# Hybrid trunk kernel: the side work of the gate phase (LRU inputs and gates, MLA scores, GLA norm of the last pair) is moved to other chunk slots on PE, ScalarE and VectorE

A Trainium2 kernel in raw Bass, reviewed for correctness before it was run.

## The reference

~~~python
import jax, jax.numpy as jnp
from jax import lax
import numpy as np
D_MODEL = 4096
BATCH = 1
SEQ = 256
DEPTH = 2
MIX_WIDTH = D_MODEL
BRANCH = MIX_WIDTH // 4
S5_GROUP = 16
S5_GROUPS = BRANCH // S5_GROUP
S5_STATE = 64
S5_DT_MIN = 1e-3
S5_DT_MAX = 1e-1
MLA_NOPE = 128
MLA_ROPE = 64
MLA_V = 128
MLA_HEADS = BRANCH // MLA_V
MLA_Q_RANK = D_MODEL * 3 // 16
MLA_KV_RANK = D_MODEL // 8
ROPE_THETA = 10000.0
Q_BLOCK = 128
NEG_INF = -1e30
GLA_HEADS = 4
GLA_DV = BRANCH // GLA_HEADS
GLA_DK = GLA_DV // 2
GLA_GATE_RANK = 16
GLA_TAU = 16.0
GLA_CHUNK = 64
LRU_BLOCKS = 8
LRU_BLOCK_W = BRANCH // LRU_BLOCKS
LRU_CONV = 4
LRU_C = 8.0
NORM_EPS = 1e-6
IN_SIZES = (BRANCH, BRANCH,
            MLA_Q_RANK, MLA_KV_RANK, MLA_ROPE, BRANCH,
            GLA_HEADS * GLA_DK, GLA_HEADS * GLA_DK, BRANCH,
            GLA_GATE_RANK, BRANCH,
            BRANCH, BRANCH)
IN_COLS = 7 * BRANCH + MLA_Q_RANK + MLA_KV_RANK + MLA_ROPE + 2 * GLA_HEADS * GLA_DK + GLA_GATE_RANK
kernel_name = "hybrid_s5_mla_gla_rglru_parallel_heads"
def rms_norm(x, g):
    x32 = x.astype(jnp.float32)
    y = x32 * lax.rsqrt(jnp.mean(x32 * x32, axis=-1, keepdims=True) + NORM_EPS)
    return (y * g.astype(jnp.float32)).astype(x.dtype)
def split_cols(z):
    idx = np.cumsum(IN_SIZES)[:-1].tolist()
    return jnp.split(z, idx, axis=-1)
def linear_scan(a, b):
    def combine(left, right):
        a_l, b_l = left
        a_r, b_r = right
        return a_l * a_r, a_r * b_l + b_r
    _, h = lax.associative_scan(combine, (a, b), axis=1)
    return h
def s5_mixer(u, lam_re, lam_im, b_re, b_im, c_re, c_im, d, log_dt, w_glu, b_glu):
    bsz, seq, _ = u.shape
    f32 = jnp.float32
    lam = lax.complex(lam_re.astype(f32), lam_im.astype(f32))
    dt = jnp.exp(log_dt.astype(f32))[:, None]
    lam_bar = jnp.exp(lam * dt)
    b_c = lax.complex(b_re.astype(f32), b_im.astype(f32))
    b_bar = ((lam_bar - 1.0) / lam)[..., None] * b_c
    c_c = lax.complex(c_re.astype(f32), c_im.astype(f32))
    ug = u.astype(f32).reshape(bsz, seq, S5_GROUPS, S5_GROUP)
    bu = jnp.einsum('blgh,gph->blgp', ug.astype(jnp.complex64), b_bar)
    state = linear_scan(jnp.broadcast_to(lam_bar, bu.shape), bu)
    y = jnp.einsum('blgp,ghp->blgh', state, c_c).real + d.astype(f32) * ug
    y = jax.nn.gelu(y.reshape(bsz, seq, BRANCH))
    y = y * jax.nn.sigmoid(y @ w_glu.astype(f32) + b_glu.astype(f32))
    return y.astype(u.dtype)
def rope(x, positions):
    half = MLA_ROPE // 2
    inv_freq = 1.0 / (ROPE_THETA ** (jnp.arange(half, dtype=jnp.float32) / half))
    ang = positions.astype(jnp.float32)[..., None] * inv_freq
    cos = jnp.cos(ang)[:, :, None, :]
    sin = jnp.sin(ang)[:, :, None, :]
    x32 = x.astype(jnp.float32)
    x1, x2 = x32[..., :half], x32[..., half:]
    return jnp.concatenate([x1 * cos - x2 * sin, x2 * cos + x1 * sin], axis=-1).astype(x.dtype)
def mla_mixer(c_q, c_kv, k_rope, positions, q_norm_g, kv_norm_g, w_uq, w_uk, w_uv):
    bsz, seq, _ = c_q.shape
    dqk = MLA_NOPE + MLA_ROPE
    q = (rms_norm(c_q, q_norm_g) @ w_uq).reshape(bsz, seq, MLA_HEADS, dqk)
    q = jnp.concatenate([q[..., :MLA_NOPE], rope(q[..., MLA_NOPE:], positions)], axis=-1)
    c = rms_norm(c_kv, kv_norm_g)
    k_nope = (c @ w_uk).reshape(bsz, seq, MLA_HEADS, MLA_NOPE)
    v = (c @ w_uv).reshape(bsz, seq, MLA_HEADS, MLA_V)
    k_r = rope(k_rope[:, :, None, :], positions)
    k = jnp.concatenate([k_nope, jnp.broadcast_to(k_r, (bsz, seq, MLA_HEADS, MLA_ROPE))], axis=-1)
    scale = dqk ** -0.5
    n_blk = seq // Q_BLOCK
    q_blocks = q.reshape(bsz, n_blk, Q_BLOCK, MLA_HEADS, dqk).transpose(1, 0, 2, 3, 4)
    key_idx = jnp.arange(seq)
    def attend(args):
        q_blk, blk = args
        s = jnp.einsum('bqhd,bkhd->bhqk', q_blk, k).astype(jnp.float32) * scale
        q_idx = blk * Q_BLOCK + jnp.arange(Q_BLOCK)
        s = jnp.where(key_idx[None, :] <= q_idx[:, None], s, NEG_INF)
        p = jax.nn.softmax(s, axis=-1).astype(v.dtype)
        return jnp.einsum('bhqk,bkhd->bqhd', p, v)
    o = lax.map(attend, (q_blocks, jnp.arange(n_blk)))
    return o.transpose(1, 0, 2, 3, 4).reshape(bsz, seq, MLA_HEADS * MLA_V)
def gla_mixer(q, k, v, g_lr, w_g2, b_g, out_g):
    bsz, seq, _ = q.shape
    n_ch = seq // GLA_CHUNK
    f32 = jnp.float32
    def chunks(t, dim):
        return t.astype(f32).reshape(bsz, n_ch, GLA_CHUNK, GLA_HEADS, dim).transpose(0, 3, 1, 2, 4)
    log_a = jax.nn.log_sigmoid(g_lr.astype(f32) @ w_g2.astype(f32) + b_g.astype(f32)) / GLA_TAU
    qc = chunks(q, GLA_DK) * GLA_DK ** -0.5
    kc = chunks(k, GLA_DK)
    vc = chunks(v, GLA_DV)
    cum = jnp.cumsum(chunks(log_a, GLA_DK), axis=3)
    q_dec = qc * jnp.exp(cum)
    k_inv = kc * jnp.exp(-cum)
    causal = jnp.tril(jnp.ones((GLA_CHUNK, GLA_CHUNK), dtype=bool))
    att = jnp.where(causal, jnp.einsum('bhncd,bhnsd->bhncs', q_dec, k_inv), 0.0)
    o = jnp.einsum('bhncs,bhnsv->bhncv', att, vc)
    total = cum[:, :, :, -1:, :]
    kv = jnp.einsum('bhncd,bhncv->bhndv', kc * jnp.exp(total - cum), vc)
    decay = jnp.exp(total[:, :, :, 0, :])
    def step(s, inp):
        dec, kv_n = inp
        return dec[..., None] * s + kv_n, s
    s0 = jnp.zeros((bsz, GLA_HEADS, GLA_DK, GLA_DV), f32)
    _, s_prev = lax.scan(step, s0, (jnp.moveaxis(decay, 2, 0), jnp.moveaxis(kv, 2, 0)))
    o = o + jnp.einsum('bhncd,bhndv->bhncv', q_dec, jnp.moveaxis(s_prev, 0, 2))
    o = o.transpose(0, 2, 3, 1, 4).reshape(bsz, seq, GLA_HEADS, GLA_DV)
    o = rms_norm(o, out_g.reshape(GLA_HEADS, GLA_DV))
    return o.reshape(bsz, seq, BRANCH).astype(q.dtype)
def rglru_mixer(x, conv_w, conv_b, w_a, b_a, w_x, b_x, lam):
    bsz, seq, _ = x.shape
    f32 = jnp.float32
    xc = lax.conv_general_dilated(
        x, conv_w.reshape(LRU_CONV, 1, BRANCH).astype(x.dtype), window_strides=(1,),
        padding=((LRU_CONV - 1, 0),), dimension_numbers=('NWC', 'WIO', 'NWC'),
        feature_group_count=BRANCH) + conv_b
    xb = xc.astype(f32).reshape(bsz, seq, LRU_BLOCKS, LRU_BLOCK_W)
    r = jax.nn.sigmoid(jnp.einsum('blhi,hij->blhj', xb, w_a.astype(f32))
                       + b_a.astype(f32).reshape(LRU_BLOCKS, LRU_BLOCK_W))
    i = jax.nn.sigmoid(jnp.einsum('blhi,hij->blhj', xb, w_x.astype(f32))
                       + b_x.astype(f32).reshape(LRU_BLOCKS, LRU_BLOCK_W))
    log_a = -LRU_C * r * jax.nn.softplus(-lam.astype(f32).reshape(LRU_BLOCKS, LRU_BLOCK_W))
    gated = jnp.sqrt(-jnp.expm1(2.0 * log_a)) * (i * xb)
    h = linear_scan(jnp.exp(log_a), gated)
    return h.reshape(bsz, seq, BRANCH).astype(x.dtype)
def setup_inputs(seed: int = 0) -> dict:
    key = jax.random.key(seed)
    ks = iter(jax.random.split(key, 48))
    f32 = jnp.float32
    L = DEPTH
    def nrm(shape, scale):
        return jax.random.normal(next(ks), shape, f32) * scale
    def gain(shape):
        return 1.0 + nrm(shape, 0.02)
    x = nrm((BATCH, SEQ, D_MODEL), 1.0)
    offset = jax.random.randint(next(ks), (BATCH, 1), 0, 4096, dtype=jnp.int32)
    positions = offset + jnp.arange(SEQ, dtype=jnp.int32)[None, :]
    norm_g = gain((L, D_MODEL))
    w_in = nrm((L, D_MODEL, IN_COLS), D_MODEL ** -0.5)
    n_idx = jnp.arange(S5_STATE, dtype=f32)
    s5_lambda_re = -0.5 + nrm((L, S5_GROUPS, S5_STATE), 0.01)
    s5_lambda_im = jnp.pi * n_idx + nrm((L, S5_GROUPS, S5_STATE), 0.01)
    s5_b_re = nrm((L, S5_GROUPS, S5_STATE, S5_GROUP), (2 * S5_GROUP) ** -0.5)
    s5_b_im = nrm((L, S5_GROUPS, S5_STATE, S5_GROUP), (2 * S5_GROUP) ** -0.5)
    s5_c_re = nrm((L, S5_GROUPS, S5_GROUP, S5_STATE), (2 * S5_STATE) ** -0.5)
    s5_c_im = nrm((L, S5_GROUPS, S5_GROUP, S5_STATE), (2 * S5_STATE) ** -0.5)
    s5_d = nrm((L, S5_GROUPS, S5_GROUP), 1.0)
    s5_log_dt = jax.random.uniform(next(ks), (L, S5_GROUPS), f32,
                                   float(np.log(S5_DT_MIN)), float(np.log(S5_DT_MAX)))
    s5_w_glu = nrm((L, BRANCH, BRANCH), BRANCH ** -0.5)
    s5_b_glu = nrm((L, BRANCH), 0.01)
    s5_out_g = gain((L, BRANCH))
    mla_q_norm_g = gain((L, MLA_Q_RANK))
    mla_kv_norm_g = gain((L, MLA_KV_RANK))
    mla_w_uq = nrm((L, MLA_Q_RANK, MLA_HEADS * (MLA_NOPE + MLA_ROPE)), MLA_Q_RANK ** -0.5)
    mla_w_uk = nrm((L, MLA_KV_RANK, MLA_HEADS * MLA_NOPE), MLA_KV_RANK ** -0.5)
    mla_w_uv = nrm((L, MLA_KV_RANK, MLA_HEADS * MLA_V), MLA_KV_RANK ** -0.5)
    mla_out_g = gain((L, BRANCH))
    gla_w_gate = nrm((L, GLA_GATE_RANK, GLA_HEADS * GLA_DK), GLA_GATE_RANK ** -0.5)
    gla_b_gate = nrm((L, GLA_HEADS * GLA_DK), 0.1)
    gla_out_g = gain((L, BRANCH))
    lru_conv_w = nrm((L, LRU_CONV, BRANCH), LRU_CONV ** -0.5)
    lru_conv_b = nrm((L, BRANCH), 0.01)
    lru_w_a = nrm((L, LRU_BLOCKS, LRU_BLOCK_W, LRU_BLOCK_W), LRU_BLOCK_W ** -0.5)
    lru_b_a = nrm((L, BRANCH), 0.01)
    lru_w_x = nrm((L, LRU_BLOCKS, LRU_BLOCK_W, LRU_BLOCK_W), LRU_BLOCK_W ** -0.5)
    lru_b_x = nrm((L, BRANCH), 0.01)
    a0 = jax.random.uniform(next(ks), (L, BRANCH), f32, 0.9, 0.999)
    p0 = a0 ** (1.0 / LRU_C)
    lru_lambda = jnp.log(p0) - jnp.log1p(-p0)
    lru_out_g = gain((L, BRANCH))
    w_out = nrm((L, MIX_WIDTH, D_MODEL), MIX_WIDTH ** -0.5)
    final_g = gain((D_MODEL,))
    return {"x": x, "positions": positions, "norm_g": norm_g, "w_in": w_in,
            "s5_lambda_re": s5_lambda_re, "s5_lambda_im": s5_lambda_im,
            "s5_b_re": s5_b_re, "s5_b_im": s5_b_im, "s5_c_re": s5_c_re, "s5_c_im": s5_c_im,
            "s5_d": s5_d, "s5_log_dt": s5_log_dt, "s5_w_glu": s5_w_glu, "s5_b_glu": s5_b_glu,
            "s5_out_g": s5_out_g, "mla_q_norm_g": mla_q_norm_g, "mla_kv_norm_g": mla_kv_norm_g,
            "mla_w_uq": mla_w_uq, "mla_w_uk": mla_w_uk, "mla_w_uv": mla_w_uv, "mla_out_g": mla_out_g,
            "gla_w_gate": gla_w_gate, "gla_b_gate": gla_b_gate, "gla_out_g": gla_out_g,
            "lru_conv_w": lru_conv_w, "lru_conv_b": lru_conv_b, "lru_w_a": lru_w_a, "lru_b_a": lru_b_a,
            "lru_w_x": lru_w_x, "lru_b_x": lru_b_x, "lru_lambda": lru_lambda, "lru_out_g": lru_out_g,
            "w_out": w_out, "final_g": final_g}
def reference(x, positions, norm_g, w_in, s5_lambda_re, s5_lambda_im, s5_b_re, s5_b_im,
              s5_c_re, s5_c_im, s5_d, s5_log_dt, s5_w_glu, s5_b_glu, s5_out_g,
              mla_q_norm_g, mla_kv_norm_g, mla_w_uq, mla_w_uk, mla_w_uv, mla_out_g,
              gla_w_gate, gla_b_gate, gla_out_g, lru_conv_w, lru_conv_b, lru_w_a, lru_b_a,
              lru_w_x, lru_b_x, lru_lambda, lru_out_g, w_out, final_g):
    for l in range(DEPTH):
        h = rms_norm(x, norm_g[l])
        z = h @ w_in[l]
        (s5_u, s5_gate, mla_cq, mla_ckv, mla_kr, mla_gate, gla_q, gla_k, gla_v,
         gla_glr, gla_gate, lru_u, lru_gate) = split_cols(z)
        y_s5 = rms_norm(s5_mixer(s5_u, s5_lambda_re[l], s5_lambda_im[l], s5_b_re[l], s5_b_im[l],
                                 s5_c_re[l], s5_c_im[l], s5_d[l], s5_log_dt[l], s5_w_glu[l],
                                 s5_b_glu[l]), s5_out_g[l]) * jax.nn.silu(s5_gate)
        y_mla = rms_norm(mla_mixer(mla_cq, mla_ckv, mla_kr, positions, mla_q_norm_g[l],
                                   mla_kv_norm_g[l], mla_w_uq[l], mla_w_uk[l], mla_w_uv[l]),
                         mla_out_g[l]) * jax.nn.silu(mla_gate)
        y_gla = gla_mixer(gla_q, gla_k, gla_v, gla_glr, gla_w_gate[l], gla_b_gate[l],
                          gla_out_g[l]) * jax.nn.silu(gla_gate)
        y_lru = rms_norm(rglru_mixer(lru_u, lru_conv_w[l], lru_conv_b[l], lru_w_a[l], lru_b_a[l],
                                     lru_w_x[l], lru_b_x[l], lru_lambda[l]),
                         lru_out_g[l]) * jax.nn.silu(lru_gate)
        y = jnp.concatenate([y_s5, y_mla, y_gla, y_lru], axis=-1)
        x = x + y @ w_out[l]
    return rms_norm(x, final_g)
_drawn_inputs = setup_inputs
def setup_inputs(seed=0):
    import zlib
    import numpy as np
    out = dict(_drawn_inputs(seed))
    spreads = {}
    factors = {'s5_lambda_re': 8.0,
     's5_lambda_im': 2.699,
     's5_b_re': 3.827,
     's5_b_im': 3.781,
     's5_c_re': 3.872,
     's5_c_im': 3.802,
     's5_log_dt': 2.727,
     's5_b_glu': 8.0,
     's5_out_g': 7.333,
     'mla_q_norm_g': 8.0,
     'mla_kv_norm_g': 5.829,
     'mla_out_g': 7.434,
     'gla_b_gate': 3.59,
     'gla_out_g': 7.608,
     'lru_b_a': 8.0,
     'lru_b_x': 8.0,
     'lru_out_g': 7.476,
     'final_g': 2.814}
    for name, (base, spread) in spreads.items():
        noise = np.random.default_rng([zlib.crc32(name.encode()), seed]).standard_normal(out[name].shape)
        drawn = base * np.exp(spread * noise) if base else spread * noise
        out[name] = __import__('jax').numpy.asarray(drawn.astype(out[name].dtype))
    for name, factor in factors.items():
        out[name] = (out[name] * factor).astype(out[name].dtype)
    return out
~~~

## The kernel before

This version passed the check below.

Parts that the change does not touch are left out, as marked.

~~~python
import numpy as np
import concourse.bass as bass
from concourse import mybir
from contextlib import ExitStack
P = 128
L = 2
T = 256
D = 4096
KT = D // P
BR = D // 4
G8 = BR // P
QR, KVR, ROPE = D * 3 // 16, D // 8, 64
CQ, CKV = QR // P, KVR // P
CC = 256
CH_HALF = KT // 2
CH_PAIR = 2 * CH_HALF
CH_GLU = 4
N_PRE, N_MID = 0, 9 * CH_PAIR
N_GATE = N_MID + 2 * CH_PAIR + 4 * CH_GLU + 40
N_OUT = N_GATE + G8 * CH_PAIR
N_LAYER = N_OUT + 8 * CH_PAIR
H_PRE, H_MID, H_GATE = 0, 18, 40
H_OUT = H_GATE + 2 * G8
H_LAYER = H_OUT + 16
C_LAYER = 6
MID_GLU = 3 * CH_HALF
MID_V3 = MID_GLU + 4 * CH_GLU
MID_QKV = MID_V3 + CH_HALF
MID_END = MID_QKV + 40
def _head_parts():
    parts, pads, c = [], [], MID_QKV
    for kind, count, chunks in (("k", 4, 2), ("v", 4, 2), ("r", 2, 3), ("q", 4, 3)):
        for i in range(count):
            parts.append((kind, i, c, chunks))
            c += chunks
            if kind != "r" and i % 2 == 1:
                pads.append(c)
                c += 1
    assert c == MID_END
    return parts, pads
PARTS, PADS = _head_parts()
MID_ROPE = PARTS[8][2]
PART_SLOT = (0, 1, 2, 3, 4, 5, 6, 7, 8, 11, 14, 15, 16, 17)
TURN_SLOT = {(0, 0): 9, (0, 1): 10, (1, 0): 12, (1, 1): 13}
def _stores(slot):
    return sum(1 for u in range(slot % 3, slot, 3) if u not in (8, 11))
PART_AT = {c + n: (p, kind, i, n, chunks) for p, (kind, i, c, chunks) in enumerate(PARTS) for n in range(chunks)}
Y_LAST = {5: 0, 8: 1, 11: 2, 14: 3, 21: 4, 22: 5}
Y_OUT = {p - 6: p for p in range(6, 16)}
RAW, W2, LOOK = 8, 4, 3
Z_S5, Z_KG, Z_YMLA, Z_QK, Z_LRU, NZ = 0, 10, 11, 12, 20, 36
Z_LATENT = (8, 9, 28, 29, 30, 31, 32, 33, 34, 35)
(C_CONV, C_CONVB, C_BA, C_BX, C_LAM, C_LRUG, C_MLAG, C_GLAG, C_GLAB, C_S5G, C_S5D) = (0, 4, 5, 6, 7, 8, 9, 10, 11,
                                                                                         12, 13)
NPG_IN = 14
C_F0, C_SR, C_NSI, C_R, C_SP2, C_HBA, C_HBX, C_NSP4, NPG = 14, 18, 22, 26, 30, 31, 32, 33, 34
K_PERM1, K_PERM2, K_ID, K_AMASK, K_GMASK, K_CMASK, K_IOTA, K_HEAD, NK = 0, 128, 256, 384, 640, 768, 1024, 1280, 1536
S_NORM, S_QG, S_KVG, S_BGLU, S_FG, S_INVF, NS = 0, 32, 38, 42, 50, 82, 83
EPS = 1e-6
MAGIC = 12582912.0
TWO_PI = 6.283185
SCALE = float(128 + ROPE) ** -0.5
TAU = 16.0
HEAVY = 1.0e30
def trunk(nc, w, x, pos, const, small, pg_in, s5raw, mixw_d, s5w_d, wg2_d, out):
    F, R, I = mybir.dt.float32, mybir.dt.float32r, mybir.dt.int32
    ACT, ALU, AX = mybir.ActivationFunctionType, mybir.AluOpType, mybir.AxisListType
    ctx = ExitStack()
    with ctx:
        def sb(name, shape, dt=F):
            return ctx.enter_context(nc.sbuf_tensor(name, shape, dt))
        def sem(name):
            return ctx.enter_context(nc.semaphore(name))
        xres = nc.dram_tensor("xres", (P, KT, T), F).ap()
        heads = nc.dram_tensor("heads", (L * G8, P, 4, T), F).ap()
        hb = sb("hb", [P, KT, 2, T], R)
        raw = sb("raw", [P, RAW, 2, CC])
        w2 = sb("w2", [P, W2, 2, 2, CC], R)
        zb = sb("zb", [P, NZ, T])
        vb = sb("vb", [P, G8, 2, P])
        gl = sb("gl", [P, G8, 2, T], R)
        half_lo = sb("half_lo", [P, 2, T])
        gate = sb("gate", [P, 2, 2, T])
        kc = sb("kc", [P, NK])
        sm_all = sb("sm_all", [P, L, NS])
        sm = sb("sm", [P, NS])
        pg_all = sb("pg_all", [P, L, G8, NPG_IN])
        pgl = sb("pgl", [P, G8, NPG])
# ... lines 89 to 137 left out
        LATENTS = ((32, gl[:, 0:2]), (34, gl[:, 2:4]), (8, gl[:, 4:6]), (28, gl[:, 6:8]), (30, lx[:, 0:2]))
        STORES = (6, 6, 4)
# ... lines 140 to 142 left out
        ps = ctx.enter_context(nc.psum_tensor("ps", [P, 8, 512], F))
        B_BU, B_Y, B_A, B_B = 4, 5, 6, 7
        BANKS_BU = (B_BU, B_B, B_A, B_Y)
# ... lines 146 to 157 left out
        squares_made, sx_ready, x_ready = sem("squares_made"), sem("sx_ready"), sem("x_ready")
        hf_ready, h_hi_ready, h_ready = sem("hf_ready"), sem("h_hi_ready"), sem("h_ready")
        cols_ready, rms_ready, rcol_ready, rstd_ready = (sem("cols_ready"), sem("rms_ready"), sem("rcol_ready"),
                                                         sem("rstd_ready"))
# ... lines 162 to 248 left out
        def _(pe):
# ... lines 250 to 319 left out
            with pe.Fori(0, L) as l:
                n_l, h_l, c_l = l * N_LAYER, l * H_LAYER, l * C_LAYER
                pe.wait_ge(sx_ready, l + 1)
                pe.wait_ge(last_squared, l + 1)
                columns([(sx, ssq[:, 0, :], ssq[:, 1, :])], B_Y)
                spread([ps[:, B_BU, 0:T]], c_l + 1)
                for c in range(CH_PAIR):
                    if c % CH_HALF == 0:
# ... lines 328 to 331 left out
                def pre_pair(i, steps, one=False):
                    n0, h0 = n_l + i * CH_PAIR, h_l + i * 2
                    for c in range(CH_PAIR):
                        if c % CH_HALF == 0:
                            pe.wait_ge(acc_read, h0 + (c // CH_HALF + 1))
                        chunk(n0, c, c // CH_HALF, tiles=(0,) if one and c >= CH_HALF else (0, 1))
                        if c in steps:
                            steps[c]()
# ... lines 340 to 361 left out
                steps.update({21: k_turn, 24: k_sum, 34: lambda: s5_out(l * G8 + 7, h_l + H_MID + 2), 46: latent_columns,
                              50: lambda: spread([ps[:, B_B, 0:T], ps[:, B_B, T:]], c_l + 2), 70: glu_columns,
                              74: lambda: spread([ps[:, B_BU, 0:T]], c_l + 3)})
                def head_turn(i):
                    pe.wait_ge(acc_read, h_l + (H_MID + 8 + 8 + i + 3))
# ... lines 367 to 402 left out
                def gate_pair(g, last=False):
                    it = l * G8 + g
                    n0, h0 = n_l + N_GATE + g * CH_PAIR, h_l + H_GATE + g * 2
                    def lru_gates():
                        pe.wait_ge(xc_ready, it + 1)
                        pe.wait_ge(mix_loaded, it * 16 + 16)
                        pe.wait_ge(st_ready, it + 1)
                        mm(ps[:, B_B, 0:T], mixw[:, 0, :], xc[:, :], start=True, stop=True)
                        mm(ps[:, B_B, T:], mixw[:, 1, :], xc[:, :], start=True, stop=True).then_inc(ri_ready, 1)
                    def mla_scores():
                        pe.wait_ge(hd_loaded, it * 16 + 16)
                        pe.wait_ge(rotated, l * 4 + 5)
# ... lines 415 to 425 left out
                    def mla_out():
# ... lines 427 to 429 left out
                        mm(ps[:, B_A, P:T], hd[:, 3, P:T], probt[:, 2, :], start=False, stop=True).then_inc(o_ready, 1)
                    def gla_gate():
                        pe.wait_ge(wg2_loaded, it * 16 + 16)
                        pe.wait_ge(lru_act, it + 2)
                        mm(ps[:, B_B, 0:T], wg2[64:80, :], kg[64:80, :], start=True, stop=True).then_inc(la_ready, 1)
                    def gla_scores():
                        pe.wait_ge(qk_ready, it + 1)
                        pe.wait_ge(ym_ready, it + 2)
                        for b in range(2):
                            mm(ps[:, B_A, P * b:P * b + P], ki[:, P * b:P * b + P], qd[:, P * b:P * b + P],
                               start=True, stop=True)
                        for b in range(2):
                            last = nc.tensor.transpose(ps[:, B_A, T + P * b:T + P * b + P], ke[:, P * b:P * b + P],
                                                       kc[:, K_ID:K_ID + P])
                        last.then_inc(att_ready, 1)
                    def gla_states():
                        pe.wait_ge(ket_copied, it + 1)
                        pe.wait_ge(cum_ready, it + 1)
                        pe.wait_ge(vs_ready, it + 1)
                        if last:
                            pe.wait_ge(hf_ready, l * 32 + (16 + 5 + 1))
                        mm(ps[:, B_B, 0:P], probt[0:64, 0, :], vs[0:64, 0, :], start=True, stop=True)
                        mm(ps[:, B_Y, 0:P], probt[64:128, 0, :], vs[64:128, 0, :], start=True, stop=True)
                        mm(ps[:, B_B, 2 * P:3 * P], probt[0:64, 1, :], vs[0:64, 1, :], start=True,
                           stop=True).then_inc(kvs_ready, 1)
                    def gla_out():
                        pe.wait_ge(att_masked, it + 1)
                        pe.wait_ge(st_ready, it + 2)
                        for b in range(2):
                            mm(ps[:, B_A, P * b:P * b + P], vs[:, b, :], attm[:, b, :], start=True, stop=True)
                            for c in (1,) if b == 0 else (2, 3):
                                r = slice(64 * c, 64 * c + 64)
                                last = mm(ps[:, B_A, r], st[:, c - 1, :], qd[:, r], start=False, stop=True,
                                          skip_group_check=True)
                        last.then_inc(og_ready, 1)
                    def gla_columns():
                        pe.wait_ge(yg_squared, l * G8 + 6)
                        pe.wait_ge(st_ready, it + 1)
                        columns([(ssq[:, i, :],) for i in (2, 3, 4)], B_B)
                    def gla_spread():
                        pe.wait_ge(hf_ready, l * 32 + (16 + 1))
                        spread([ps[:, B_BU, T:], ps[:, B_Y, 0:T], ps[:, B_Y, T:]], c_l + 4)
                    def lru_mla_columns():
                        pe.wait_ge(yl_squared, it + 1)
                        pe.wait_ge(ym_squared, it + 1)
                        pe.wait_ge(st_ready, it + 2)
                        columns([(ssq[:, 0, :],), (ssq[:, 1, :],)], B_B)
                    steps = {5: [lru_gates], 6: [mla_scores], 9: [gla_gate],
                             17: [mla_turn], 20: [mla_out], 22: [gla_scores], 25: [gla_states],
                             29: [gla_out]}
                    if last:
                        steps[0] = [gla_columns]
                        steps[7] = [gla_spread]
                        steps[28] = [lru_mla_columns]
                        steps[31] = [lambda: spread([ps[:, B_B, 0:T], ps[:, B_B, T:]], c_l + 5)]
                    for c in range(CH_PAIR):
                        if c % CH_HALF == 0:
                            pe.wait_ge(acc_read, h0 + (c // CH_HALF + 1))
                        chunk(n0, c, c // CH_HALF)
                        for step in steps.get(c, ()):
                            step()
                with pe.Fori(0, G8 - 1) as g:
                    gate_pair(g)
                gate_pair(G8 - 1, last=True)
                for c in range(CH_PAIR):
                    if c % CH_HALF == 0:
                        pe.wait_ge(acc_read, h_l + (H_OUT + c // CH_HALF + 1))
                    if c < CH_HALF:
                        pe.wait_ge(h_ready, l * 32 + (16 + c + 1))
                    chunk(n_l + N_OUT, c, c // CH_HALF, src=gl if c % CH_HALF < 4 else hb)
                    if c == 1:
                        pe.wait_ge(yg_squared, l * G8 + G8)
                        pe.wait_ge(yg_ready, l * G8 + (G8 + 1))
                        columns([(ssq[:, 5, :],)], B_A)
                    if c == 5:
                        spread([ps[:, B_A, 0:T]], c_l + 6)
                with pe.Fori(1, 8) as i:
                    n0, h0 = n_l + N_OUT + i * CH_PAIR, h_l + H_OUT + i * 2
                    for c in range(CH_PAIR):
                        if c % CH_HALF == 0:
                            pe.wait_ge(acc_read, h0 + (c // CH_HALF + 1))
                        chunk(n0, c, c // CH_HALF, src=gl if c % CH_HALF < 4 else hb)
            pe.wait_ge(sx_ready, L + 1)
            pe.wait_ge(last_squared, L + 1)
            columns([(sx, ssq[:, 0, :], ssq[:, 1, :])], B_Y)
            spread([ps[:, B_BU, 0:T]], C_LAYER * L + 1)
        @block.scalar
        def _(act):
            own = Own(act, act_own)
            A = nc.scalar.activation
            EPS1, EPS4, HALF_PI, ONE = cst[:, 0:1], cst[:, 1:2], cst[:, 2:3], cst[:, 3:4]
            def hi(n0, c, count=1):
                s, d = (c + LOOK) % RAW, (c + LOOK) % W2
# ... lines 523 to 532 left out
            def split_hi(k, count, dst=hb):
                act.wait_ge(hf_ready, count)
                A(dst[:, 2 * k:2 * k + 2, 0, :], hf[k % 3][:, :, :], ACT.Copy).then_inc(h_hi_ready, 1)
            for i in range(8):
# ... lines 537 to 580 left out
            with act.Fori(0, L) as l:
                n_l, h_l, c_l = l * N_LAYER, l * H_LAYER, l * C_LAYER
                rms(c_l + 1, 2, D, EPS1)
                split_hi(0, l * 32 + 1)
                split_hi(1, l * 32 + 2)
# ... lines 586 to 591 left out
                def pre_pair(i, steps, one=False):
                    n0, h0 = n_l + i * CH_PAIR, h_l + i * 2
                    for c in range(CH_PAIR):
# ... lines 595 to 597 left out
                        if c % CH_HALF == CH_HALF - 1:
                            evac(h0 + c // CH_HALF, c // CH_HALF, n0 + (c + 1), 1 if one and c >= CH_HALF else 2)
                def lam_exponent():
                    act.wait_ge(lam_ready, l + 1)
# ... lines 602 to 622 left out
                def latent_root():
                    act.wait_ge(cols_ready, c_l + 2)
                    A(ncol[:, 0:2], ps[:, B_Y, 0:2], ACT.Sqrt, bias=EPS1, scale=1.0 / QR)
                    A(ncol[:, 2:4], ps[:, B_Y, 2:4], ACT.Sqrt, bias=EPS1, scale=1.0 / KVR).then_inc(rms_ready, 1)
# ... lines 627 to 665 left out
                steps[47] = [latent_root]
                steps[72] = [lambda: rms(c_l + 3, 2, BR, EPS4)]
                for n, at in enumerate((65, 66, 67, 69, 73)):
                    steps[at] = steps.get(at, []) + [lambda n=n: lat_hi(n)]
                for p, (kind, i, c, chunks) in enumerate(PARTS):
                    steps[c + chunks - 1] = steps.get(c + chunks - 1, []) + [lambda p=p: part_evac(p)]
                    if kind != "r" and c + chunks < MID_END:
                        steps[c + chunks] = steps.get(c + chunks, []) + [lambda p=p: store_part(p)]
                for i, at in enumerate((MID_ROPE + 7, MID_ROPE + 10)):
                    steps[at] = steps.get(at, []) + [lambda i=i: store_rotated(i, 0), lambda i=i: store_rotated(i, 1)]
                for c in range(MID_END):
# ... lines 677 to 681 left out
                    for step in steps.get(c, ()):
                        step()
                    if c % CH_HALF == CH_HALF - 1 and (c < MID_GLU or MID_V3 <= c < MID_QKV):
                        h = H_MID + (c // CH_HALF if c < MID_GLU else 7)
                        evac(h_l + h, h % 2, n_l + (N_MID + c + 1))
# ... lines 687 to 695 left out
                def gate_pair(g, last=False):
                    it = l * G8 + g
                    n0, h0 = n_l + N_GATE + g * CH_PAIR, h_l + H_GATE + g * 2
                    def silu_set():
                        nc.scalar.preload_act_table_set("silu_and_others")
                    def lru_tanh():
                        act.wait_ge(ri_ready, it + 1)
                        act.wait_ge(yl_ready, it + 1)
# ... lines 704 to 707 left out
                        own.do(A(tw[:, :], trti[:, 0, :], ACT.Tanh, bias=pg[:, C_SP2:C_SP2 + 1],
                                 scale=pg[:, C_SP2:C_SP2 + 1]))
                    def lru_root():
                        own.wait()
                        own.do(A(sq[:, :], tw[:, :], ACT.Sqrt))
# ... lines 713 to 734 left out
                    def exp_set():
                        nc.scalar.preload_act_table_set("natural_log_exp_and_others")
                    def gla_gate():
                        act.wait_ge(la_ready, it + 1)
                        A(ga[:, :], ps[:, B_B, 0:T], ACT.Abs, bias=pg[:, C_GLAB:C_GLAB + 1]).then_inc(la_abs, 1)
# ... lines 740 to 743 left out
                        A(gb[:, :], gb[:, :], ACT.Ln, bias=ONE).then_inc(la_act, 1)
                    def gla_decays():
                        act.wait_ge(cum_ready, it + 1)
                        own.do(A(ep[:, :], cum[:, :], ACT.Exp, scale=1.0 / TAU))
                        own.do(A(ga[:, :], cum[:, :], ACT.Exp, scale=-1.0 / TAU))
                    def gla_rest(chunks):
                        for c in chunks:
                            r = slice(64 * c, 64 * c + 64)
                            last = A(gb[:, r], cum[:, r], ACT.Exp, bias=tot[:, c:c + 1], scale=-1.0 / TAU)
                            if c < 3:
                                own.do(last)
                            else:
                                last.then_inc(gla_exp, 1)
                    def gla_turn():
                        act.wait_ge(att_ready, it + 1)
                        A(probt[:, 0:2, :].rearrange("p a t -> p (a t)"), ps[:, B_A, T:], ACT.Copy).then_inc(ket_copied, 1)
                    def gla_out():
                        act.wait_ge(og_ready, it + 1)
                        act.wait_ge(iter_done, it + 1)
                        A(yg[:, :], ps[:, B_A, 0:T], ACT.Copy).then_inc(yg_ready, 1)
                    def next_mix():
                        act.wait_ge(ri_ready, it + 1)
                        act.wait_ge(la_ready, it + 1)
                        act.dma_start(mixw[:, :, :], mixw_d[it + 1]).then_inc(mix_loaded, 16)
                        act.dma_start(wg2[64:80, :], wg2_d[it + 1]).then_inc(wg2_loaded, 16)
                    def inputs():
                        act.wait_ge(iter_done, it + 1)
                        act.wait_ge(pg_ready, it + 1)
                        A(xc[:, :], zb[:, g + Z_LRU, :], ACT.Identity, bias=pg[:, C_CONVB:C_CONVB + 1],
                          scale=pg[:, C_CONV + 3:C_CONV + 4]).then_inc(xc_begun, 1)
                    def first_gates():
                        evac(h0, 0, n0 + CH_HALF)
                    def first_silu():
                        act.wait_ge(acc_read, h0 + 3)
                        A(gate[:, 0, :, :], gate[:, 0, :, :], ACT.Silu).then_inc(silu_ready, 1)
                    def second_gates():
                        evac(h0 + 1, 1, n0 + CH_PAIR)
                    def second_silu():
                        act.wait_ge(acc_read, h0 + 4)
                        A(gate[:, 1, :, :], gate[:, 1, :, :], ACT.Silu).then_inc(silu_ready, 1)
                    steps = {0: [inputs], 5: [lru_tanh],
                             9: [lru_root], 10: [exp_set, gla_gate], 11: [lru_exp, gla_ln], 12: [mla_exp],
                             14: [gla_decays], 15: [lambda: gla_rest((0, 1))], 16: [lambda: gla_rest((2, 3))],
                             17: [silu_set], 18: [mla_turn], 19: [first_gates], 20: [first_silu], 21: [mla_out],
                             22: [] if last else [head_load], 23: [gla_turn], 26: [next_mix], 30: [gla_out]}
                    def gla_root():
                        act.wait_ge(cols_ready, c_l + 4)
                        A(ncol[:, 0:6], ps[:, B_B, 0:6], ACT.Sqrt, bias=EPS1, scale=1.0 / (BR // 4)).then_inc(rms_ready, 1)
                    if last:
                        steps[1] = [gla_root, silu_set]
                        for at, p in Y_LAST.items():
                            steps[at + 1] = steps.get(at + 1, []) + [lambda p=p: split_y(p)]
                        steps[29] = [lambda: rms(c_l + 5, 4, BR, EPS1, B_B), silu_set]
                    for c in range(CH_PAIR):
                        if c > 0:
                            hi(n0, c)
                        for step in steps.get(c, ()):
                            step()
                    if not last:
                        second_gates()
                        hi(n0, CH_PAIR)
                        second_silu()
                    own.restart()
                    return second_gates, second_silu
                nc.scalar.preload_act_table_set("silu_and_others")
                hi(n_l + N_GATE, 0)
                with act.Fori(0, G8 - 1) as g:
                    gate_pair(g)
                second_gates, second_silu = gate_pair(G8 - 1, last=True)
                def old_x(h, k):
                    act.dma_start(gate[:, h, :, :], xres[:, k, :]).then_inc(xold_loaded[h], 16)
                def out_evac(i, h):
                    evac(h_l + H_OUT + (i * 2 + h), h, n_l + N_OUT + (i * CH_PAIR + CH_HALF * (h + 1)))
                def out_store(i, h, more):
                    act.wait_ge(outx, l * 16 + (i * 2 + (h + 1)))
                    act.dma_start(xres[:, bass.ds(i * 4 + 2 * h, 2), :], zb[:, bass.ds(i * 4 + 2 * h, 2), :]).then_inc(x_stored, 16)
                    if more:
                        old_x(h, bass.ds(i * 4 + (4 + 2 * h), 2))
                for c in range(CH_PAIR):
                    hi(n_l + N_OUT, c)
                    if c == 0:
                        second_gates()
                    if c == 1:
                        second_silu()
                    if c == 2:
                        rms(c_l + 6, 2, BR // 4, EPS1, B_A)
                    if c == 6:
                        act.wait_ge(x_saved, 64)
                        act.wait_ge(x_stored, 16 * (16 * l + 1))
                        act.wait_ge(iter_done, l * G8 + (G8 + 1))
# ... lines 834 to 862 left out
        def _(dve):
            own = Own(dve, dve_own)
            V = nc.vector
# ... lines 866 to 870 left out
            def evac(h0, half, dst, tiles=2):
                dve.wait_ge(lo_copied, h0 + 1)
                V.tensor_tensor(dst, half_lo[:, 0:tiles, :], ps[:, 2 * half:2 * half + tiles, T:],
                                ALU.add).then_inc(acc_read, 1)
            def reciprocals(count, cols):
                dve.wait_ge(rms_ready, count)
                V.reciprocal(rcol[:, 0:cols], ncol[:, 0:cols]).then_inc(rcol_ready, 1)
            def h_mul(c, n):
                if c >= 3:
                    dve.wait_ge(h_ready, n + (c - 2))
                for q in range(2):
                    k = 2 * c + q
                    last = V.scalar_tensor_tensor(out=hf[c % 3][:, q, :], in0=zb[:, k, :], scalar=sm[:, k:k + 1],
                                                  in1=ps[:, B_BU, 0:T], op0=ALU.mult, op1=ALU.mult)
                last.then_inc(hf_ready, 1)
            def y_mul(p, n):
                if p >= 3:
# ... lines 888 to 901 left out
                V.tensor_tensor(hf[p % 3][:, :, :], src, r.unsqueeze(1).to_broadcast([P, 2, T]),
                                ALU.mult).then_inc(hf_ready, 1)
            bu = [ps[:, b, :].rearrange("p (a t) -> p a t", a=2) for b in BANKS_BU]
            def s5_rotate(it, j):
# ... lines 906 to 983 left out
            with dve.Fori(0, L) as l:
                n_l, h_l, c_l = l * N_LAYER, l * H_LAYER, l * C_LAYER
                def lru_abs():
                    dve.wait_ge(small_loaded, 32)
# ... lines 988 to 1072 left out
                def latent(k):
                    if k == CQ:
                        dve.wait_ge(rstd_ready, c_l + 2)
                    r = ps[:, B_B, 0:T] if k < CQ else ps[:, B_B, T:]
                    V.scalar_tensor_tensor(out=zb[:, Z_LATENT[k], :], in0=zb[:, Z_LATENT[k], :],
                                           scalar=sm[:, S_QG + k:S_QG + k + 1], in1=r, op0=ALU.mult,
                                           op1=ALU.mult).then_inc(latents_ready, 1)
                own.chain(V.tensor_copy(sm[:, :], sm_all[:, l, :]))
                reciprocals(c_l + 1, 2)
                dve.wait_ge(rstd_ready, c_l + 1)
                for c in range(3):
                    h_mul(c, l * 32)
# ... lines 1085 to 1134 left out
                for q in range(4):
                    steps[37 + 2 * q] = [lambda q=q: gelu_lo(q)]
                steps[48] = [lambda: reciprocals(c_l + 2, 4)]
                for n, k in enumerate((6, 7, 8, 9, 0, 1, 2, 3, 4, 5)):
                    steps[53 + 2 * n] = [lambda k=k: latent(k)]
# ... lines 1140 to 1160 left out
                for m in range(4):
                    steps[52 + 4 * m] = [lambda m=m: glu_evac(m)]
                    steps[54 + 4 * m] = [lambda m=m: glu_mul(m)]
                steps[73] = steps.get(73, []) + [lambda: reciprocals(c_l + 3, 2)]
                for c in range(MID_END):
                    if c + LOOK not in PADS:
                        lo(n_l + N_MID, c, 2 if c + LOOK - 1 in PADS else 1)
                    for step in steps.get(c, ()):
                        step()
                    if c % CH_HALF == CH_HALF - 1 and (c < MID_GLU or MID_V3 <= c < MID_QKV):
                        v = c // CH_HALF if c < MID_GLU else 3
                        h = H_MID + (v if c < MID_GLU else 7)
                        evac(h_l + h, h % 2, vb[:, 2 * v:2 * v + 2, :, :].rearrange("p g t d -> p t g d"))
                own.restart()
                def gate_pair(g, last=False):
                    it = l * G8 + g
                    n0, h0 = n_l + N_GATE + g * CH_PAIR, h_l + H_GATE + g * 2
                    def conv(d):
                        if d == 1:
                            dve.wait_ge(xc_begun, it + 1)
# ... lines 1181 to 1241 left out
                        own.pause()
                        m = kc[:, K_GMASK:K_GMASK + P].bitcast(I).unsqueeze(1).to_broadcast([P, 2, P])
                        V.copy_predicated(attm[:, :, :], m, ps[:, B_A, 0:T].rearrange("p (b s) -> p b s", b=2))\
                            .then_inc(att_masked, 1)
                    def gla_state():
                        dve.wait_ge(kvs_ready, it + 1)
                        own.do(V.tensor_copy(st[:, 0, :], ps[:, B_B, 0:P]))
                    def gla_state2():
                        own.wait()
                        for c in (1, 2):
                            last = V.scalar_tensor_tensor(out=st[:, c, :], in0=st[:, c - 1, :],
                                                          scalar=ep[:, 64 * c + 63:64 * c + 64],
                                                          in1=ps[:, B_Y, 0:P] if c == 1 else ps[:, B_B, 2 * P:3 * P],
                                                          op0=ALU.mult, op1=ALU.add)
                            if c == 1:
                                own.chain(last)
                        last.then_inc(st_ready, 1)
                    def first_gates():
                        evac(h0, 0, gate[:, 0, :, :])
                    def gated(dst, y, c_gain, gt):
                        own.do(V.scalar_tensor_tensor(out=dst, in0=y[:, :], scalar=pg[:, c_gain:c_gain + 1], in1=gt,
                                                      op0=ALU.mult, op1=ALU.mult))
                    def lru_gated():
                        dve.wait_ge(silu_ready, it * 2 + 1)
                        dve.wait_ge(yl_squared, it + 1)
                        gated(zb[:, g + Z_LRU, :], yl, C_LRUG, gate[:, 0, 0, :])
                    def mla_gated():
                        dve.wait_ge(ym_squared, it + 1)
                        gated(zb[:, g + Z_YMLA, :], ym, C_MLAG, gate[:, 0, 1, :])
                    def second_gates():
                        evac(h0 + 1, 1, gate[:, 1, :, :])
                    def second_gated():
                        dve.wait_ge(silu_ready, it * 2 + 2)
                        z = zb[:, g + Z_S5, :]
                        own.do(V.scalar_tensor_tensor(out=z, in0=z, scalar=pg[:, C_S5G:C_S5G + 1], in1=gate[:, 1, 1, :],
                                                      op0=ALU.mult, op1=ALU.mult))
                        dve.wait_ge(yg_squared, it + 1)
                        gated(vb[:, g, :, :].rearrange("p t d -> p (t d)"), yg, C_GLAG, gate[:, 1, 0, :])
                        own.wait()
                        dve.sem_inc(iter_done, 1)
                    steps = {0: [lambda: conv(1), lambda: conv(2)], 1: [lambda: conv(3)],
                             9: [row_max], 12: [lru_in, gla_log], 13: [gla_cum], 14: [prob_norm], 15: [lru_in2],
                             16: [lru_scan], 17: [gla_qk], 18: [gla_k], 19: [first_gates], 24: [gla_mask],
                             26: [gla_state], 27: [gla_state2], 29: [lru_gated], 30: [mla_gated]}
                    if last:
                        steps[2] = [lambda: reciprocals(c_l + 4, 6)]
                        for at, p in Y_LAST.items():
                            steps[at] = steps.get(at, []) + [lambda p=p: y_mul(p, l * 32 + 16)]
                        steps[30] = steps[30] + [lambda: reciprocals(c_l + 5, 4)]
                    for c in range(CH_PAIR):
                        if c > 0:
                            lo(n0, c)
                        if c == 0:
                            dve.wait_ge(pg_ready, it + 1)
                        if last and c == 8:
                            dve.wait_ge(rstd_ready, c_l + 4)
                        for step in steps.get(c, ()):
                            step()
                    if not last:
                        second_gates()
                        lo(n0, CH_PAIR)
                        second_gated()
                        own.restart()
                    return second_gates, second_gated
                lo(n_l + N_GATE, 0)
                with dve.Fori(0, G8 - 1) as g:
                    gate_pair(g)
                second_gates, second_gated = gate_pair(G8 - 1, last=True)
                def out_end(i, h):
                    z = zb[:, bass.ds(i * 4 + 2 * h, 2), :]
                    evac(h_l + H_OUT + (i * 2 + h), h, z)
                    dve.wait_ge(acc_read, h_l + H_OUT + (i * 2 + (h + 3)))
                    dve.wait_ge(xold_loaded[h], l * 128 + (i * 16 + 16))
                    V.tensor_tensor(z, z, gate[:, h, :, :], ALU.add).then_inc(outx, 1)
                for c in range(CH_PAIR):
                    lo(n_l + N_OUT, c)
                    if c == 0:
                        second_gates()
                        dve.wait_ge(rstd_ready, c_l + 5)
                    if c == 2:
                        second_gated()
                    if c == 3:
                        reciprocals(c_l + 6, 2)
                    if c == 9:
                        dve.wait_ge(rstd_ready, c_l + 6)
                    if c in Y_OUT:
                        y_mul(Y_OUT[c], l * 32 + 16)
                    if c == CH_HALF:
                        out_end(0, 0)
                own.restart()
                with dve.Fori(1, 8) as i:
                    for c in range(CH_PAIR):
                        lo(n_l + N_OUT + i * CH_PAIR, c)
                        if c == 0:
                            out_end(i - 1, 1)
                        if c == CH_HALF:
                            out_end(i, 0)
                out_end(7, 1)
            reciprocals(C_LAYER * L + 1, 2)
            dve.wait_ge(rstd_ready, C_LAYER * L + 1)
            dve.wait_ge(x_stored, 16 * (16 * L + 1))
# ... lines 1343 to 1348 left out
        def _(pool):
            own = Own(pool, pool_own)
            G = nc.gpsimd
# ... lines 1352 to 1422 left out
            with pool.Fori(0, L) as l:
                h_l, c_l = l * H_LAYER, l * C_LAYER
                for k in range(KT // 2):
                    split_lo(k, l * 32 + (k + 1))
# ... lines 1427 to 1434 left out
                for k in range(CQ + CKV):
# ... lines 1436 to 1440 left out
                    pool.wait_ge(latent_squared, 10 * l + (k + 1))
                pool.wait_ge(cols_ready, c_l + 2)
                own.pause()
                own.chain(G.memset(ssq[:, :, :], 0.0))
# ... lines 1445 to 1463 left out
                for n in (2, 3, 4):
                    lat_lo(n)
                pool.wait_ge(cols_ready, c_l + 3)
                pool.wait_ge(lru_prep, l + 1)
                own.restart()
# ... lines 1469 to 1566 left out
def kernel(**inputs):
    import concourse.bacc as _bacc
    from concourse.bass_utils import run_bass_kernel_spmd as _run
    inp = {k: np.asarray(v) for k, v in inputs.items()}
    fp = np.float32
    arrays = {}
# ... lines 1573 to 1578 left out
    small[:, 0, S_INVF] = np.tile(fp(1) / fp(10000.0) ** f, 4)
# ... lines 1580 to 1617 left out
    aps = {k: nc.dram_tensor(f"in_{k}", a.shape, mybir.dt.from_np(a.dtype), kind="ExternalInput").ap()
           for k, a in arrays.items()}
    out = nc.dram_tensor("out", (P, KT, T), mybir.dt.float32, kind="ExternalOutput").ap()
# ... lines 1621 to 1624 left out
~~~

## The change

The change moves side work in `gate_pair` to later chunks so that the first chunks of each pair run without waiting on the convolution. `inputs` and `conv` start at chunk 2, and the MLA scores go ahead of the LRU gates. In the last pair the GLA square root joins `lru_root` so that both use one Sqrt table set. Its reciprocal, spread and first scaled GLA tile (`y_mul(3)`) move back to match, and the three S5 tiles finish before the spread writes their bank.

~~~diff
--- before.py
+++ after.py
@@ -44,9 +44,9 @@
 TURN_SLOT = {(0, 0): 9, (0, 1): 10, (1, 0): 12, (1, 1): 13}
 def _stores(slot):
     return sum(1 for u in range(slot % 3, slot, 3) if u not in (8, 11))
 PART_AT = {c + n: (p, kind, i, n, chunks) for p, (kind, i, c, chunks) in enumerate(PARTS) for n in range(chunks)}
-Y_LAST = {5: 0, 8: 1, 11: 2, 14: 3, 21: 4, 22: 5}
+Y_LAST = {5: 0, 8: 1, 11: 2, 16: 3, 21: 4, 22: 5}
 Y_OUT = {p - 6: p for p in range(6, 16)}
 RAW, W2, LOOK = 8, 4, 3
 Z_S5, Z_KG, Z_YMLA, Z_QK, Z_LRU, NZ = 0, 10, 11, 12, 20, 36
 Z_LATENT = (8, 9, 28, 29, 30, 31, 32, 33, 34, 35)
@@ -466,21 +466,21 @@
                         pe.wait_ge(yg_squared, l * G8 + 6)
                         pe.wait_ge(st_ready, it + 1)
                         columns([(ssq[:, i, :],) for i in (2, 3, 4)], B_B)
                     def gla_spread():
-                        pe.wait_ge(hf_ready, l * 32 + (16 + 1))
+                        pe.wait_ge(hf_ready, l * 32 + (16 + 3))
                         spread([ps[:, B_BU, T:], ps[:, B_Y, 0:T], ps[:, B_Y, T:]], c_l + 4)
                     def lru_mla_columns():
                         pe.wait_ge(yl_squared, it + 1)
                         pe.wait_ge(ym_squared, it + 1)
                         pe.wait_ge(st_ready, it + 2)
                         columns([(ssq[:, 0, :],), (ssq[:, 1, :],)], B_B)
-                    steps = {5: [lru_gates], 6: [mla_scores], 9: [gla_gate],
+                    steps = {5: [mla_scores], 6: [lru_gates], 9: [gla_gate],
                              17: [mla_turn], 20: [mla_out], 22: [gla_scores], 25: [gla_states],
                              29: [gla_out]}
                     if last:
                         steps[0] = [gla_columns]
-                        steps[7] = [gla_spread]
+                        steps[13] = [gla_spread]
                         steps[28] = [lru_mla_columns]
                         steps[31] = [lambda: spread([ps[:, B_B, 0:T], ps[:, B_B, T:]], c_l + 5)]
                     for c in range(CH_PAIR):
                         if c % CH_HALF == 0:
@@ -780,18 +780,18 @@
                         evac(h0 + 1, 1, n0 + CH_PAIR)
                     def second_silu():
                         act.wait_ge(acc_read, h0 + 4)
                         A(gate[:, 1, :, :], gate[:, 1, :, :], ACT.Silu).then_inc(silu_ready, 1)
-                    steps = {0: [inputs], 5: [lru_tanh],
+                    steps = {2: [inputs], 6: [lru_tanh],
                              9: [lru_root], 10: [exp_set, gla_gate], 11: [lru_exp, gla_ln], 12: [mla_exp],
                              14: [gla_decays], 15: [lambda: gla_rest((0, 1))], 16: [lambda: gla_rest((2, 3))],
                              17: [silu_set], 18: [mla_turn], 19: [first_gates], 20: [first_silu], 21: [mla_out],
                              22: [] if last else [head_load], 23: [gla_turn], 26: [next_mix], 30: [gla_out]}
                     def gla_root():
                         act.wait_ge(cols_ready, c_l + 4)
                         A(ncol[:, 0:6], ps[:, B_B, 0:6], ACT.Sqrt, bias=EPS1, scale=1.0 / (BR // 4)).then_inc(rms_ready, 1)
                     if last:
-                        steps[1] = [gla_root, silu_set]
+                        steps[9] = [lru_root, gla_root]
                         for at, p in Y_LAST.items():
                             steps[at + 1] = steps.get(at + 1, []) + [lambda p=p: split_y(p)]
                         steps[29] = [lambda: rms(c_l + 5, 4, BR, EPS1, B_B), silu_set]
                     for c in range(CH_PAIR):
@@ -1278,23 +1278,23 @@
                         dve.wait_ge(yg_squared, it + 1)
                         gated(vb[:, g, :, :].rearrange("p t d -> p (t d)"), yg, C_GLAG, gate[:, 1, 0, :])
                         own.wait()
                         dve.sem_inc(iter_done, 1)
-                    steps = {0: [lambda: conv(1), lambda: conv(2)], 1: [lambda: conv(3)],
+                    steps = {2: [lambda: conv(1), lambda: conv(2)], 3: [lambda: conv(3)],
                              9: [row_max], 12: [lru_in, gla_log], 13: [gla_cum], 14: [prob_norm], 15: [lru_in2],
                              16: [lru_scan], 17: [gla_qk], 18: [gla_k], 19: [first_gates], 24: [gla_mask],
                              26: [gla_state], 27: [gla_state2], 29: [lru_gated], 30: [mla_gated]}
                     if last:
-                        steps[2] = [lambda: reciprocals(c_l + 4, 6)]
+                        steps[10] = [lambda: reciprocals(c_l + 4, 6)]
                         for at, p in Y_LAST.items():
                             steps[at] = steps.get(at, []) + [lambda p=p: y_mul(p, l * 32 + 16)]
                         steps[30] = steps[30] + [lambda: reciprocals(c_l + 5, 4)]
                     for c in range(CH_PAIR):
                         if c > 0:
                             lo(n0, c)
-                        if c == 0:
+                        if c == 2:
                             dve.wait_ge(pg_ready, it + 1)
-                        if last and c == 8:
+                        if last and c == 16:
                             dve.wait_ge(rstd_ready, c_l + 4)
                         for step in steps.get(c, ()):
                             step()
                     if not last:
~~~

## The check

The check is the build for the chip, then a run in the instruction-level simulator with its race detector on. The run must end, and the outputs must be finite and agree with the reference within bounds. The ways it can end:

A. it passes
B. a data race: two accesses to the same memory (SBUF, PSUM or DRAM) that nothing orders, a PSUM bank conflict among them
C. a semaphore race: a wait that different increments can meet, or an increment or clear that is not ordered with a wait and can change what the wait sees
D. deadlock or hang: instructions wait on each other for ever, whether the build finds the cycle, the simulator stops, or the run times out
E. NaN or inf turns up in an output or on the way
F. wrong values: finite, but they differ from the reference by more than the check allows
G. a read of memory that was never written or still holds another tile's data, or an access out of bounds
H. the build refuses the kernel: no space, an operand or instruction that the hardware rules do not allow, or a check of the builder such as low-precision accumulation
I. the chip stops the program with an error

## The review, before the run

**Convolution and LRU gates, all pairs.** ScalarE runs `inputs` at step 2, VectorE runs `conv` at 2 and 3, and PE runs `lru_gates` at 6. With `LOOK` = 3, PE chunk 6 needs the weight halves made at step 3 of each producer. Nothing before `inputs` waits on `xc_ready`, so there is no cycle. `lru_tanh` at 6 waits for `ri_ready` from PE step 6, whose chunk needs only `hi` from step 3. Safe.

**`mla_scores` at PE step 5.** It no longer stands behind the `xc_ready` wait. The previous pair's last readers of `B_A` are ScalarE `gla_out` (step 30) and VectorE `gla_mask` (step 24). Chunk 5 needs the halves both engines make at their step 2 of this pair, after those reads. Safe, though some waits in this function are not shown.

**`B_BU` and `B_Y` in the last pair.** `y_mul(0..2)` run at 5, 8 and 11. `gla_spread` at 13 now waits for `l * 32 + (16 + 3)`, so all three are finished before PE writes `B_BU`. VectorE waits for `rstd_ready` `c_l + 4` at chunk 16, ahead of `y_mul(3)`. `gla_states` still waits for 16 + 6 before it writes `B_Y`. Counts agree.

**Progress in the last pair.** `gla_root` (ScalarE 9) feeds `reciprocals` (VectorE 10). That feeds `gla_spread` (PE 13), which feeds the wait at VectorE 16. PE chunk 13 needs VectorE step 10 and chunk 16 needs step 13. No cycle. `split_y` is appended after the new lists, so nothing is lost there.

**`B_B` in the last pair: the place that deserves the least trust.** PE step 0 still runs `columns([...], B_B)`, and the six sums are meant to stay in `ps[:, B_B, 0:6]` until `gla_root` reads them. Before, that read was at ScalarE step 1. The `hi` of step 2 followed it, and chunk 5 needs that `hi`, so `lru_gates` on PE could not write first.

Now the read is at ScalarE step 9. PE step 6 runs `mm(ps[:, B_B, 0:T], mixw[:, 0, :], xc[:, :], start=True, stop=True)` over the same columns on all partitions. `lru_tanh` waits for `ri_ready`, so ScalarE reaches `gla_root` only after that overwrite. The wait for `cols_ready` proves that the sums were once written, not that they are still there.

A second writer is not ordered at all. PE step 9 runs `gla_gate`, which writes `ps[:, B_B, 0:T]`. It waits for `wg2_loaded` and for `lru_act` at `it + 2`. ScalarE `gla_gate` at step 10 waits for `la_ready`, so that `lru_act` increment must come by step 9 at the latest. `lru_tanh` is the natural source, and even `lru_root` stands before `gla_root`.

PE chunk 9 needs only the `hi` of step 6. In the other direction, ScalarE's `hi` at 9 fills slot 12 % 4 = 0 and needs only chunk 8 released. So the `gla_root` read and the `gla_gate` write have no edge either way. The two engines touch one bank in the same quadrants, which the Trainium skill's page "PSUM — Partial Sum Buffer" says must be kept apart by semaphores.

**Values.** Whichever product is read, its entries have both signs, and `Sqrt` of value/256 + 1e-6 gives NaN for about half of them. Unless the check stops them on the way, these would pass through `reciprocals` and the spread into `y_mul(3..5)`. If the race were not reported first, NaN would turn up in the output or on the way.

**Other rules.** No shape, dtype or allocation changes, and no semaphore gains or loses an increment. The first seven pairs of layer 0 have no `gla_root`, so the fault first appears in pair 7.

Chances: A 3%, B 65%, C 1%, D 3%, E 18%, F 8%, G 1%, H 0.5%, I 0.5%.

Forecast: B

## The result

The version failed with a data race.

~~~text
PsumBankConflict: PSUM bank conflict (core 0): Activation READ(ps) and the earlier PE WRITE(ps) both use PSUM bank 7, partitions 0-31, and nothing orders them: the earlier instruction is PE instruction #5370 and engine Activation is only synchronized with PE instructions through #5361. Two engines may not access one 2048-byte PSUM bank within the same 32-partition quadrant at the same time, reads included and whether or not their bytes overlap (here partitions 0-127 on PE and 0-127 on Activation): the bank is one single-ported RAM per partition and the hardware does not arbitrate. On trn2 the NEFF runs to completion and NRT reports TRAINIUM_NC_ERROR_TYPE_PSUM_COLLISION (NRT_EXEC_COMPLETED_WITH_ERR, code 1004), a colliding read can return corrupted data and a colliding Activation or DVE write is mostly dropped; measured for every pairing of a PE write, an Activation read or write and a DVE read or write in one block, clean across quadrants and across banks. Order the two with a semaphore wait, or put them on different banks. (neuron-cc's scheduler fences such pairs, in a pass concourse does not run; Tile serializes the accesses to each PSUM bank.)
Prior Instruction I-4478 :  PE Matmult wait:S[lru_act]>=R[PE_tmp_3062] out=[dt.float32@ps_set+3584:[[4096, 128], [1, 256]]] in=[dt.float32@zb_set+592384:[[9216, 16], [1, 256]], dt.float32@wg2_set+8192:[[128, 16], [1, 128]]] start_tensor_calc=True stop_tensor_calc=True tile_size=(32, 128) tile_position=(64, 0)  update:S[la_ready]++1
Current Instruction I-8194 : ACT Activation wait:S[cols_ready]>=R[Activation_tmp_8191] out=[dt.float32@ncol_set:[[12, 128], [1, 6]]] in=[dt.float32@ps_set+3584:[[4096, 128], [1, 6]], dt.float32@cst_set:[[4, 128], [1, 1]], 0.00390625, 0] func=ActivationFunctionType.Sqrt  update:S[rms_ready]++1
~~~

## The repair

A later version passed the same check. Against the failing version:

~~~diff
--- before.py
+++ after.py
@@ -459,19 +459,19 @@
                             mm(ps[:, B_A, P * b:P * b + P], vs[:, b, :], attm[:, b, :], start=True, stop=True)
                             for c in (1,) if b == 0 else (2, 3):
                                 r = slice(64 * c, 64 * c + 64)
                                 last = mm(ps[:, B_A, r], st[:, c - 1, :], qd[:, r], start=False, stop=True,
                                           skip_group_check=True)
                         last.then_inc(og_ready, 1)
                     def gla_columns():
                         pe.wait_ge(yg_squared, l * G8 + 6)
                         pe.wait_ge(st_ready, it + 1)
-                        columns([(ssq[:, i, :],) for i in (2, 3, 4)], B_B)
+                        columns([(ssq[:, i, :],) for i in (2, 3, 4)], B_Y)
                     def gla_spread():
                         pe.wait_ge(hf_ready, l * 32 + (16 + 3))
                         spread([ps[:, B_BU, T:], ps[:, B_Y, 0:T], ps[:, B_Y, T:]], c_l + 4)
                     def lru_mla_columns():
                         pe.wait_ge(yl_squared, it + 1)
                         pe.wait_ge(ym_squared, it + 1)
                         pe.wait_ge(st_ready, it + 2)
                         columns([(ssq[:, 0, :],), (ssq[:, 1, :],)], B_B)
                     steps = {5: [mla_scores], 6: [lru_gates], 9: [gla_gate],
@@ -782,19 +782,19 @@
                         act.wait_ge(acc_read, h0 + 4)
                         A(gate[:, 1, :, :], gate[:, 1, :, :], ACT.Silu).then_inc(silu_ready, 1)
                     steps = {2: [inputs], 6: [lru_tanh],
                              9: [lru_root], 10: [exp_set, gla_gate], 11: [lru_exp, gla_ln], 12: [mla_exp],
                              14: [gla_decays], 15: [lambda: gla_rest((0, 1))], 16: [lambda: gla_rest((2, 3))],
                              17: [silu_set], 18: [mla_turn], 19: [first_gates], 20: [first_silu], 21: [mla_out],
                              22: [] if last else [head_load], 23: [gla_turn], 26: [next_mix], 30: [gla_out]}
                     def gla_root():
                         act.wait_ge(cols_ready, c_l + 4)
-                        A(ncol[:, 0:6], ps[:, B_B, 0:6], ACT.Sqrt, bias=EPS1, scale=1.0 / (BR // 4)).then_inc(rms_ready, 1)
+                        A(ncol[:, 0:6], ps[:, B_Y, 0:6], ACT.Sqrt, bias=EPS1, scale=1.0 / (BR // 4)).then_inc(rms_ready, 1)
                     if last:
                         steps[9] = [lru_root, gla_root]
                         for at, p in Y_LAST.items():
                             steps[at + 1] = steps.get(at + 1, []) + [lambda p=p: split_y(p)]
                         steps[29] = [lambda: rms(c_l + 5, 4, BR, EPS1, B_B), silu_set]
                     for c in range(CH_PAIR):
                         if c > 0:
                             hi(n0, c)
                         for step in steps.get(c, ()):
~~~

## Which parts matter

Each of these was run through the same check:

- only the part of the repair at lines 468 to 468 (from `columns([(ssq[:, i, :],) for i in (2, 3, 4)], B_B)`) of the failing version: failed with a data race, as before

## Why

The accused read is `gla_root` on ScalarE. The message shows a Sqrt that waits on `cols_ready`, writes six columns of `ncol`, scales by 0.00390625 (1/256, that is `1.0 / (BR // 4)`) and increments `rms_ready`. The earlier write is `gla_gate` on PE: it waits on `lru_act`, reads `wg2` at tile position 64 and increments `la_ready`. Its output offset 3584 is 7 × 512, so the bank is `B_B`.

One line of the change brings them together. The line `steps[1] = [gla_root, silu_set]` became `steps[9] = [lru_root, gla_root]`. The sums that `gla_root` reads are still made at PE step 0, in `columns([...], B_B)`.

Before the change the read came at ScalarE step 1. The `hi` of step 2 follows it and prepares chunk 5. With `LOOK` = 3, PE could not reach `lru_gates`, then at step 5, before the read was over.

After the change the read follows the `hi` of step 9. Of ScalarE's `hi` calls, PE chunk 9 needs none later than that of step 6, so PE can issue `gla_gate` before the read. ScalarE first waits on this pair's `la_ready` at step 10, after the read. PE's own wait is on `lru_act`, whose increment is not printed; if ScalarE makes it, it must come no later than `lru_root` for PE to serve step 10. So nothing orders the write and the read in either direction. That fits "only synchronized with PE instructions through #5361": ScalarE knows that PE has passed some earlier point, but not `gla_gate`, #5370. The matmuls of `chunk` are not printed, so the eight instructions between cannot be counted out.

The `gla_gate` writes of earlier pairs are excluded, because ScalarE waited on `la_ready` for each of them. The clash is therefore inside a last pair. The message does not print the layer.

A second fault lies on the same bank, and it is ordered. At PE step 6 `lru_gates` writes `ps[:, B_B, 0:T]`, and `lru_tanh` waits for its `ri_ready` at ScalarE step 6. By step 9 the sums are already gone. A semaphore between `gla_root` and `gla_gate` would remove this message and still take the root of the wrong data (not run).

The repair has two lines that belong together. `columns(...)` now writes `B_Y`, and `gla_root` reads `ps[:, B_Y, 0:6]`. No PE write to `B_Y` in the printed code lies between step 0 and `gla_spread` at step 13. Chunk 13 needs the `hi` of ScalarE step 10, which follows the read at step 9. The write at step 0 is safe against the previous pair, because `gla_columns` waits for `st_ready` at `it + 1`, and that increment follows VectorE's read of `B_Y` in `gla_state2`. So the repair cures both the unordered access and the overwritten sums.

The run of parts tests one half alone. With only `columns` moved, the check failed with a data race as before, because `gla_root` still read `B_B`. The read's move is thus needed. Moving only the read is not run; it would leave the sums in `B_B` and read something else from `B_Y`.

The evidence does not settle what values the faulty version would have produced, since the run stopped at the conflict. Parts of `hi`, `chunk`, `lru_tanh` and `mla_scores` are not printed. That no unprinted line disturbs `B_Y` rests on the repaired version passing.

## On a chip

Yes. The Trainium skill's page "PSUM — Partial Sum Buffer" says that a PE write and a ScalarE read on the same bank and quadrant at once raise a collision error and can return wrong data. By the code, the sums have also been overwritten by `lru_gates` before the read, so the root would be wrong even in runs where the two never overlap (not run).

## The review in hindsight

The review was right, and named both the pair of instructions and the bank. The deciding step was to ask how long the six sums must live in `B_B` once their reader moves: "The wait for `cols_ready` proves that the sums were once written, not that they are still there."

It then listed the other PE writers of that bank up to step 9 and tested each for an edge. It separated `lru_gates`, which is ordered and only destroys the data, from `gla_gate`, which has no order: "So the `gla_root` read and the `gla_gate` write have no edge either way." That separation is why it chose the race over NaN, and the message names exactly that pair.

Its claim that about half of the roots would be NaN was never tested, because the run stopped first.

## What to carry to other kernels

When a reader of a PSUM bank is moved later, list every access to that bank that can fall between the producer and the reader's new place or alongside the read, and ask of each both whether it destroys the data and whether a semaphore orders it. A wait on the producer's semaphore shows that the data was written once; it does not hold off the next writer. When data moves to another bank, producer and reader must move together: here moving only the producer left the race as it was.
